# A change to a kernel

A Trainium2 kernel in Tile. Each change is traced through the code before it is run; then its result is given, and at the end why.

## The inputs

From the reference program:

~~~python
D_MODEL = 1024
BATCH = 1
SEQ = 1024
DEPTH = 1
DEC_BATCH = 8
DEC_SEQ = 4
PAST_LEN = 8192
PAGE_SIZE = 128
LRU_BW = 128
D_RNN = (4 * D_MODEL // 3) // LRU_BW * LRU_BW
LRU_BLOCKS = D_RNN // LRU_BW
CONV_W = 4
LRU_C = 8.0
GLA_HEADS = 4
GLA_DK_TOTAL = D_MODEL // 2
GLA_DV_TOTAL = D_MODEL
GLA_DK = GLA_DK_TOTAL // GLA_HEADS
GLA_DV = GLA_DV_TOTAL // GLA_HEADS
GLA_RANK = 16
GLA_TAU = 16.0
GLA_CHUNK = 16
D_FF = ((8 * D_MODEL // 3 + 255) // 256) * 256
EPS = 1e-6
IN_SIZES = (D_RNN, D_RNN, GLA_DK_TOTAL, GLA_DK_TOTAL, GLA_DV_TOTAL, GLA_DV_TOTAL, GLA_RANK, D_MODEL, D_MODEL)
N_IN = sum(IN_SIZES)
kernel_name = "hybrid_rglru_gla_adaln_decode_step"
_drawn_inputs = setup_inputs
def setup_inputs(seed: int = 0) -> dict:
    key = jax.random.key(seed)
    ks = jax.random.split(key, 32)
    nrm = jax.random.normal
    D = D_MODEL
    u = jax.random.uniform(ks[20], (DEPTH, D_RNN), minval=0.9, maxval=0.999)
    s = u ** (1.0 / LRU_C)
    lru_lambda = jnp.log(s) - jnp.log1p(-s)
    return {
        "x_prompt": nrm(ks[0], (BATCH, SEQ, D)),
        "x_sample": nrm(ks[1], (DEC_BATCH, DEC_SEQ, D)),
        "c_prompt": nrm(ks[2], (BATCH, D)),
        "c_sample": nrm(ks[3], (DEC_BATCH, D)),
        "state_conv": nrm(ks[4], (DEPTH, DEC_BATCH, CONV_W - 1, D_RNN)) * 0.5,
        "state_lru": nrm(ks[5], (DEPTH, DEC_BATCH, D_RNN)) * 0.5,
        "state_gla": nrm(ks[6], (DEPTH, DEC_BATCH, GLA_HEADS, GLA_DK, GLA_DV)) * 0.3,
        "norm1_g": 1.0 + 0.05 * nrm(ks[7], (DEPTH, D)),
        "norm2_g": 1.0 + 0.05 * nrm(ks[8], (DEPTH, D)),
        "ada_w": nrm(ks[9], (DEPTH, D, 6 * D)) * (0.3 * D ** -0.5),
        "ada_b": 0.05 * nrm(ks[10], (DEPTH, 6 * D)),
        "w_in": nrm(ks[11], (DEPTH, D, N_IN)) * D ** -0.5,
        "conv_w": nrm(ks[12], (DEPTH, CONV_W, D_RNN)) * CONV_W ** -0.5,
        "conv_b": 0.02 * nrm(ks[13], (DEPTH, D_RNN)),
        "lru_wa": nrm(ks[14], (DEPTH, LRU_BLOCKS, LRU_BW, LRU_BW)) * LRU_BW ** -0.5,
        "lru_ba": 0.02 * nrm(ks[15], (DEPTH, D_RNN)),
        "lru_wx": nrm(ks[16], (DEPTH, LRU_BLOCKS, LRU_BW, LRU_BW)) * LRU_BW ** -0.5,
        "lru_bx": 0.02 * nrm(ks[17], (DEPTH, D_RNN)),
        "lru_lambda": lru_lambda,
        "gla_wa2": nrm(ks[18], (DEPTH, GLA_RANK, GLA_DK_TOTAL)) * GLA_RANK ** -0.5,
        "gla_ba": 1.0 + 0.1 * nrm(ks[19], (DEPTH, GLA_DK_TOTAL)),
        "gla_norm_g": 1.0 + 0.05 * nrm(ks[21], (DEPTH, GLA_DV_TOTAL)),
        "proj_a": nrm(ks[22], (DEPTH, D_RNN, D)) * D_RNN ** -0.5,
        "proj_b": nrm(ks[23], (DEPTH, GLA_DV_TOTAL, D)) * GLA_DV_TOTAL ** -0.5,
        "w_out": nrm(ks[24], (DEPTH, D, D)) * D ** -0.5,
        "ffn_w1": nrm(ks[25], (DEPTH, D, 2 * D_FF)) * D ** -0.5,
        "ffn_w2": nrm(ks[26], (DEPTH, D_FF, D)) * D_FF ** -0.5,
        "final_g": 1.0 + 0.05 * nrm(ks[27], (D,)),
    }
def setup_inputs(seed=0):
    import zlib
    import numpy as np
    out = dict(_drawn_inputs(seed))
    spreads = {}
    factors = {'norm2_g': 6.706, 'lru_ba': 8.0, 'lru_bx': 7.561, 'gla_norm_g': 8.0}
    for name, (base, spread) in spreads.items():
        noise = np.random.default_rng([zlib.crc32(name.encode()), seed]).standard_normal(out[name].shape)
        drawn = base * np.exp(spread * noise) if base else spread * noise
        out[name] = __import__('jax').numpy.asarray(drawn.astype(out[name].dtype))
    for name, factor in factors.items():
        out[name] = (out[name] * factor).astype(out[name].dtype)
    return out
~~~

## The kernel

This version passes the check below. Parts that the changes do not touch are left out, as marked.

~~~python
from contextlib import ExitStack
import concourse.bass as bass
import concourse.tile as tile
from concourse import mybir
from concourse._compat import with_exitstack
F32 = mybir.dt.float32
F32R = mybir.dt.float32r
I32 = mybir.dt.int32
AF = mybir.ActivationFunctionType
OP = mybir.AluOpType
AX = mybir.AxisListType
PSUM = bass.MemoryType.PSUM
P = 128
D = 1024
KD = 8
NR = 10
NH = 4
NF = 22
NB = 8
TS = 4
HP = 512
NS = NB * TS
WID = (HP, HP + NS)
CHUNKS = ([(0, HP)], [(0, 272), (272, 272)])
LEVELS = (64, 32, 16, 8, 4, 2, 1)
EPS = 1e-6
EARLY = 4
AHEAD = 70
def starts_of(w):
    return [min(i, w - P) for i in range(0, w, P)]
GSPLIT = (6, 5)
V_N1, V_N2, V_ADAB, V_CW, V_CB = 0, 8, 16, 64, 104
V_BA, V_BX, V_LAM, V_GBA, V_GN, V_FG = 114, 124, 134, 144, 148, 156
V_TOT = 164
T_UX, T_UG, T_Q, T_K, T_V, T_R, T_GA, T_GB = 0, 10, 20, 24, 28, 36, 44, 52
def bc(ap, shape):
    return ap.to_broadcast(shape)
@with_exitstack
def hybrid_layer(ctx, tc, I, O):
    nc = tc.nc
    pe, act, dve, pool, sp = nc.tensor, nc.scalar, nc.vector, nc.gpsimd, nc.sync
    cp = ctx.enter_context(tc.tile_pool(name="cp", bufs=1))
    wp = ctx.enter_context(tc.tile_pool(name="wp", bufs=3))
    hp = ctx.enter_context(tc.tile_pool(name="hp", bufs=8))
    sbig = ctx.enter_context(tc.tile_pool(name="sbig", bufs=17))
    xp = ctx.enter_context(tc.tile_pool(name="xp", bufs=8))
    tp = ctx.enter_context(tc.tile_pool(name="tp", bufs=6))
    axp = ctx.enter_context(tc.tile_pool(name="axp", bufs=2, space=PSUM))
    def S(name, dt=F32):
        return sbig.tile([P, 2 * 544], dt, tag="S", name=name)
    def T(name, w=544):
        return tp.tile([P, w], F32, tag="t", name=name)
    def ACC(name):
        return tp.tile([P, 544], F32, tag="acc", name="acc" + name, bufs=2)
    mmp = ExitStack()
    mmk = [0, None]
    def mm_pool(banks):
        mmp.close()
        mmk[:] = banks, mmp.enter_context(tc.tile_pool(name=f"mm{banks}", bufs=6 // banks, space=PSUM))
    def mm(name):
        return mmk[1].tile([P, mmk[0], 512], F32, tag="mm", name=name)
    def ax(name):
        return axp.tile([P, 512], F32, tag="ax", name=name)
    ct = cp.tile([P, KD, 9], F32, name="ct")
    sp.dma_start(ct, I["cT"])
    vec = cp.tile([P, V_TOT], F32, name="vec")
    sp.dma_start(vec, I["vec"])
    ident = cp.tile([P, P], F32, name="ident")
    pool.dma_start(ident, I["ident"])
    lmask = cp.tile([P, 7, 64], F32, name="lmask")
    bmask = cp.tile([P, NB], F32, name="bmask")
    hlru0 = cp.tile([P, NR, NB], F32, name="hlru0")
    sconv = cp.tile([P, NR, NB, 3], F32, name="sconv")
    def load_later():
        for t, src in (lmask, "lmask"), (bmask, "bmask"), (hlru0, "slru"), (sconv, "sconv"):
            sp.dma_start(t, I[src])
    wa2 = cp.tile([P, NH, P], F32R, name="wa2")
    ones = cp.tile([P, 1], F32, name="ones")
    pool.memset(ones, 1.0)
    rmask = cp.tile([P, 544], F32, name="rmask")
# ... lines 81 to 83 left out
    hist = cp.tile([P, NR, 3], F32, name="hist")
    pool.memset(hist, 0.0)
    hlast = cp.tile([P, NR], F32, name="hlast")
    sfin = cp.tile([P, NH, 256], F32, name="sfin")
    tails = cp.tile([P, NR, 36], F32, name="tails")
    mod = cp.tile([P, 48, 9], F32, name="mod")
    gains = cp.tile([P, 4, KD, 9], F32, name="gains")
    shd = cp.tile([P, 2, KD, NB], F32, name="shd")
    def load_raw(src, n, name):
        raw = wp.tile([P, 1024], F32, tag="raw", name=name + "_raw")
        sp.dma_start(raw[:, :n], src)
        return raw
    def load_w(src, n, name):
        raw = load_raw(src, n, name)
        hl = wp.tile([P, 2, 1024], F32R, tag="hl", name=name + "_hl", bufs=3)
        with tc.high_priority(AHEAD):
            act.activation(hl[:, 0, :n], raw[:, :n], AF.Copy)
            dve.tensor_sub(hl[:, 1, :n], raw[:, :n], hl[:, 0, :n].bitcast(F32))
        return hl
    held = {}
    def load_kept(key, src, n, name, last):
        if key in held:
            return held.pop(key)
        hl = load_w(src, n, name)
        if last:
            held[key] = hl
        return hl
    def load_apart(src, name):
        raw = load_raw(src, 1024, name)
        hi, lo = S(name + "_hi", F32R), S(name + "_lo", F32R)
        act.activation(hi[:, :1024], raw, AF.Copy)
        dve.tensor_sub(lo[:, :1024], raw, hi[:, :1024].bitcast(F32))
        return Apart(hi, lo)
    class Apart:
        def __init__(s, *of):
            s.of = of
        def __getitem__(s, at):
            rows, u, cols = at
            return s.of[u][rows, cols]
    def w_in_tile(t, name):
        return load_w(I["w_in"][t], 1024, name)
    def split(dst, src, n):
        act.activation(dst[:, 0:n], src, AF.Copy)
        dve.tensor_sub(dst[:, n:2 * n], src, dst[:, 0:n].bitcast(F32))
    cth = cp.tile([P, KD, 32], F32, name="cth")
# ... lines 129 to 131 left out
    def groups(t, n):
        return t.rearrange("p (j g m) -> p j m g", g=4, m=32)[:, :, 0:n, :]
    def ada_load(cc, k0, k1):
        raws = []
        for kk in range(k0, k1):
            raw = S(f"ada{cc}{kk}")
            sp.dma_start(raw[:, :1024], I["ada_w"][cc, kk])
            raws.append(raw)
        return raws
    def ada_chunk(cc, raws=None):
        ps = ax(f"adaps{cc}")
        for kk in range(0, 4, 2):
            two = raws[kk:kk + 2] if raws else ada_load(cc, kk, kk + 2)
            for g in range(4):
                pe.matmul(ps[32 * g:32 * g + 32, :], cth[:, 2 * kk + g, :], two[g // 2][:, (g % 2) * 512:(g % 2 + 1) * 512],
                          start=(kk == 0), stop=(kk == 2))
            yield 1.0
        row = T(f"adar{cc}")
        act.activation(row[:, :512], ps, AF.Copy)
        tps = ax(f"adat{cc}")
        for i in range(4):
            pe.transpose(tps[:, i * P:(i + 1) * P], row[:, i * P:(i + 1) * P], ident)
        mo = mod[:, 4 * cc:4 * cc + 4, :]
        dve.tensor_reduce(mo, groups(tps, 9), axis=AX.X, op=OP.add)
# ... lines 156 to 159 left out
    def ada_derive(cc, mo):
        ch, j = cc // 2, 4 * (cc % 2)
        if ch in (1, 4):
            g0 = (V_N1 if ch == 1 else V_N2) + j
            dve.scalar_tensor_tensor(gains[:, ch // 4, j:j + 4, :], mo, 1.0, bc(vec[:, g0:g0 + 4].unsqueeze(2), [P, 4, 9]),
                                     op0=OP.add, op1=OP.mult)
        if ch in (0, 3):
            sl = shd[:, ch // 3, j:j + 4, :]
            dve.tensor_sub(sl, mo[:, :, 1:9], bc(mo[:, :, 0:1], [P, 4, NB]))
        if ch in (2, 5):
            dve.tensor_scalar_mul(gains[:, 2 if ch == 2 else 3, j:j + 4, :], mo, 0.5)
    def ada_rest():
        for cc in range(4, 12):
            yield from ada_chunk(cc)
    vh = cp.tile([P, 28], F32, name="vh")
    lw = cp.tile([P, 6, NR], F32, name="lw")
    sp4 = cp.tile([P, NR], F32, name="sp4")
    def derive():
        wraw = S("wa2raw")
        w3 = wraw[:, :NH * P].rearrange("p (h m) -> p h m", m=P)
        pool.dma_start(w3, I["wa2"])
        act.activation(wa2, w3, AF.Copy)
        dve.tensor_sub(wa2[96:112], w3[96:112], wa2[96:112].bitcast(F32))
        dve.tensor_scalar_mul(vh[:, 0:20], vec[:, V_BA:V_BA + 20], 0.5)
# ... lines 184 to 199 left out
    def rsqrt(dst, ssq, n, scale, name):
        w = cp.tile([P, 3, 16], F32, name="rs_" + name, tag="rs", bufs=2)
        a, t = w[:, 0, :n], w[:, 1, :n]
        yi = cp.tile([P, 16], I32, name="ri_" + name, tag="ri", bufs=2)
# ... lines 204 to 212 left out
    def drain(g):
        for _ in g:
            pass
    def chain(*gs):
        for g in gs:
            yield from g
    def weave(g, extra, n):
        for w in g:
            yield w + sum(next(extra, 0.0) for _ in range(n))
    def side(g, extra):
        for w in g:
            next(extra, None)
            yield w
        yield from extra
    def mix(main, fill):
        credit = 0.0
        for want in main:
            credit = min(credit, 3.0) - want
            while credit < 0:
                got = next(fill, None)
                if got is None:
                    break
                credit += got
    class Half:
        def __init__(s, hf):
            s.hf, s.N = hf, WID[hf]
            s.n = "ab"[hf]
            s.whole = (0, s.N, None, None)
            s.parts = [(0, 256, 0, 0), (256, 256, 0, 256)] if hf == 0 else [(0, 272, 0, 0), (272, 272, 1, 0)]
            s.adas = ada_rest() if hf == 0 else iter(())
            s.early = {}
        def ada(s, n):
            return sum(next(s.adas, 0.0) for _ in range(n))
        def pv(s, ps):
            return ps[:, 0, :] if s.hf == 0 else ps[:, :, :272]
        def sv(s, t):
            return t if s.hf == 0 else t.rearrange("p (c n) -> p c n", c=2)
        def cols(s, part):
            return slice(part[0], part[0] + part[1])
        def psv(s, ps, part):
            return s.pv(ps) if part[2] is None else ps[:, part[2], part[3]:part[3] + part[1]]
        def gemm(s, ps, hl, nk, rhs, k0=0, first=True, last=True, part=None, hk=0):
            N = s.N
# ... lines 256 to 259 left out
            for kt in range(nk):
                x = rhs[k0 + kt]
                wh = hl[:, 0, (hk + kt) * P:(hk + kt + 1) * P]
                wl = hl[:, 1, (hk + kt) * P:(hk + kt + 1) * P]
                st, en = first and kt == 0, last and kt == nk - 1
                for o, w, bank, off in pieces:
                    out = ps[:, bank, off:off + w]
                    pe.matmul(out, wh, x[:, o:o + w], start=st, stop=False)
                    pe.matmul(out, wh, x[:, N + o:N + o + w], start=False, stop=False)
                    pe.matmul(out, wl, x[:, o:o + w], start=False, stop=en)
        def ssq_mm(s, ps, src, starts, col0, first, last):
            for i, o in enumerate(starts):
                pe.matmul(ps[:, col0 + i:col0 + i + 1], src[:, o:o + P], ones,
                          start=(first and i == 0), stop=(last and i == len(starts) - 1), skip_group_check=True)
        def spread(s, rstd, w, name):
            starts = starts_of(w)
# ... lines 276 to 278 left out
            for i, st in enumerate(starts):
                n = st + P - done
                o = rps[0][:, done:done + n] if done < HP else rps[1][:, :n]
                pe.matmul(o, bc(rstd[:, i:i + 1], [P, P]), ident[:, P - n:], start=True, stop=True)
                done += n
            rb = T("rb" + name)
            act.activation(rb[:, :min(w, HP)], rps[0][:, :min(w, HP)], AF.Copy)
            if w > HP:
                act.activation(rb[:, HP:w], rps[1][:, :w - HP], AF.Copy)
            return rb
        def add_sq(s, acc, x, w, i, name, apart=False):
            if i == 0:
                act.activation(acc[0][:, :w], x, AF.Square)
                return
            sq = T("sq" + name)
            act.activation(sq[:, :w], x, AF.Square)
            if i < KD - 1 or not apart:
                dve.tensor_add(acc[0][:, :w], acc[0][:, :w], sq[:, :w])
            else:
                acc.append(sq)
        def norm(s, acc, w, box, name):
            starts = starts_of(w)
            nt = len(starts)
            ps = ax("nps" + name)
            for i, a in enumerate(acc):
                s.ssq_mm(ps, a, starts, 0, i == 0, i == len(acc) - 1)
            rstd = cp.tile([P, 5], F32, name="rstd" + name, tag="rstd", bufs=2)
            rsqrt(rstd[:, :nt], ps[:, :nt], nt, 1.0 / D, name)
            yield 5
            box.append(s.spread(rstd[:, :nt], w, name))
            yield 1.5
        def modulate(s, hs, xs, rb, part, kts, gslot, sh0, name):
            N = s.N
            o, w = part[0], part[1]
            for kt in kts:
                xn = T(f"xn{name}{kt}")
                g0, b0 = gains[:, gslot, kt, 0:1], mod[:, sh0 + kt, 0:1]
                if o + w > HP:
                    e = HP - o
                    sv = lambda t: t.rearrange("p (b t) -> p b t", t=TS)
                    xv = sv(xs[kt][:, e:w])
                    fx = cp.tile([P, NB, TS], F32, tag="fx", name=f"fm{name}{kt}", bufs=2)
                    dve.tensor_mul(fx, xv, sv(rb[:, e:w]))
                    dve.tensor_mul(fx, fx, bc(gains[:, gslot, kt, 1:9].unsqueeze(2), [P, NB, TS]))
                dve.scalar_tensor_tensor(xn[:, :w], xs[kt], g0, rb[:, :w], op0=OP.mult, op1=OP.mult)
                if o + w > HP:
                    dve.tensor_add(sv(xn[:, e:w]), fx, bc(shd[:, gslot, kt, :].unsqueeze(2), [P, NB, TS]))
                if len(hs) <= kt:
                    hs.append(hp.tile([P, 2 * 544], F32R, tag="h", name=f"h{name}{kt}"))
# ... lines 328 to 332 left out
        def load_x(s):
            N = s.N
            s.xs = []
            s.acc = [ACC("1" + s.n)]
            for i in range(4):
                xt = S(f"x{s.n}{i}")
                sp.dma_start(xt[:, :2 * N], I["x" + s.n][:, i * 2 * N:(i + 1) * 2 * N])
                s.xs += [xt[:, :N], xt[:, N:2 * N]]
            for kt in range(KD):
                s.add_sq(s.acc, s.xs[kt], N, kt, f"1{s.n}{kt}", s.hf == 0)
        def norm1_sum(s):
            s.rb1 = []
            yield from s.norm(s.acc, s.N, s.rb1, "1" + s.n)
        def norm1(s):
            box = s.rb1
            s.h = []
            for q in range(2):
                if s.hf == 0 and q:
                    s.lr_half(0)
                    for i, t in enumerate((T_Q, T_Q + 1, T_K, T_K + 1)):
# ... lines 353 to 355 left out
                        ps = mm(f"early{t}")
                        s.gemm(ps, hl, 4, s.h, 0, True, False)
                        s.early[t] = ps, hl
                    a1 = ada_load(1, 0, 4)
                    yield from ada_chunk(3, a3)
                    yield from ada_chunk(1, a1)
                yield from s.modulate(s.h, s.xs, box[0], s.whole, range(4 * q, 4 * q + 4), 0, 0, "1" + s.n)
        def lr_half(s, q):
            n = s.n
            if q == 0:
# ... lines 366 to 368 left out
                r3 = raw.rearrange("p (k m) -> p k m", m=P)
                act.activation(hl[:, :1024], raw, AF.Copy)
                dve.tensor_sub(w[:, :, 32:48], r3[:, :, 32:48], w[:, :, 32:48].bitcast(F32))
                s.lr_ps = mm("lrps" + n)
            ps, w = s.lr_ps, s.lr_w
            for kt in range(4 * q, 4 * q + 4):
                for ci, (o, wd) in enumerate(CHUNKS[s.hf]):
                    pe.matmul(ps[:, ci, :wd], w[:, kt, :], s.h[kt][:, o:o + wd], start=(kt == 0), stop=False)
                    pe.matmul(ps[:, ci, :wd], w[:, kt, :], s.h[kt][:, s.N + o:s.N + o + wd], start=False, stop=(kt == KD - 1))
        def lr(s):
            n = s.n
            if s.hf:
                s.lr_half(0)
            s.lr_half(1)
            ps = s.lr_ps
            yield 3.5
            s.lrt = tp.tile([P, 544], F32R, tag="acc", name="lrt" + n, bufs=2)
            act.activation(s.sv(s.lrt[:, :s.N]), s.pv(ps), AF.Copy)
            lo = s.sv(s.lrt[64:80, :s.N])
            dve.tensor_sub(lo, s.pv(ps)[64:80], lo.bitcast(F32))
        def proj_h(s, t, name):
            if t in s.early:
                ps, hl = s.early.pop(t)
                s.gemm(ps, hl, 4, s.h, 4, False, True, hk=4)
                return ps
            ps = mm(name)
            s.gemm(ps, w_in_tile(t, name), KD, s.h)
            return ps
        def qk(s, pr, box):
            n, N = f"{s.n}{pr}", s.N
            z, q, k = S("z" + n), S("q" + n), S("k" + n)
            for i in range(2):
                ps = s.proj_h(T_Q + 2 * pr + i, f"qps{n}{i}")
                act.activation(s.sv(q[:, i * N:(i + 1) * N]), s.pv(ps), AF.Copy, scale=float(128 ** -0.5))
                yield 5.2
            for i in range(2):
                h = 2 * pr + i
                ps = mm(f"zps{n}{i}")
                for ci, (o, w) in enumerate(CHUNKS[s.hf]):
                    pe.matmul(ps[:, ci, :w], wa2[:, h, :], s.lrt[:, o:o + w], start=True, stop=True)
                act.activation(s.sv(z[:, i * N:(i + 1) * N]), s.pv(ps), AF.Identity, bias=vec[:, V_GBA + h:V_GBA + h + 1])
            yield 1.8
            for i in range(2):
                ps = s.proj_h(T_K + 2 * pr + i, f"kps{n}{i}")
                act.activation(s.sv(k[:, i * N:(i + 1) * N]), s.pv(ps), AF.Copy)
                yield 5.2
            box += [z, q, k]
        def values(s, pr, vts):
# ... lines 417 to 420 left out
            def tp_(i, c, vt, vs, vf):
                tps = ax(f"vtp{n}{i}{c}")
                for t in range(4):
                    pe.transpose(tps[:, t * P:(t + 1) * P], vf[:, t * P:(t + 1) * P], ident)
                act.activation(vt[:, :1024].rearrange("p (t v) -> p t v", t=4)[:, :, c * P:(c + 1) * P],
                               tps.rearrange("p (t v) -> p t v", t=4), AF.Copy)
                if s.hf:
                    t2 = ax(f"vtq{n}{i}{c}")
                    pe.transpose(t2[:NS, :P], vf[:, HP:], ident)
                    dve.tensor_copy(vs[0][:, c * P:(c + 1) * P], t2[:NS, :P])
                    vr = tp.tile([P, 4, NS], F32R, tag="vr", name=f"vr{n}{i}{c}", bufs=2)
                    dve.tensor_copy(vr[:, 0:3:2, :], bc(vf[:, HP:].unsqueeze(1), [P, 2, NS]))
                    dve.tensor_sub(vr[:, 1:4:2, :], bc(vf[:, HP:].unsqueeze(1), [P, 2, NS]), vr[:, 0:3:2, :].bitcast(F32))
                    t3 = ax(f"vtr{n}{i}{c}")
                    pe.transpose(t3[:, :P], vr.rearrange("p a b -> p (a b)").bitcast(F32), ident)
                    act.activation(vs[1][:, c * P:(c + 1) * P], t3[:, :P], AF.Copy)
            for i in range(2):
                vt = S(f"v{n}{i}")
# ... lines 439 to 444 left out
                for c in range(2):
                    ps = s.proj_h(T_V + 4 * pr + 2 * i + c, f"vps{n}{i}{c}")
                    vf = T(f"vf{n}{i}{c}")
                    act.activation(s.sv(vf[:, :N]), s.pv(ps), AF.Copy)
                    if pend:
                        tp_(*pend)
# ... lines 451 to 453 left out
        def gla(s, pr, z, q, k, vg, vts):
# ... lines 455 to 483 left out
            for i in range(2):
                dps = ax(f"dps{n}{i}")
                for t in range(4):
                    c = i * N + t * P
                    pe.matmul(dps[:, t * P:(t + 1) * P], k[:, c:c + P], q[:, c:c + P], start=True, stop=True)
                dve.tensor_mul(att[:, i * 512:(i + 1) * 512].rearrange("p (t j) -> p t j", t=4),
                               dps.rearrange("p (t j) -> p t j", t=4), bc(ident.unsqueeze(1), [P, 4, P]))
                yield 2
            if s.hf:
                atts = tp.tile([NS, 64], F32, tag="atts", name="atts" + n, bufs=2)
                dps = ax(f"dpss{n}")
                for i in range(2):
                    c = i * N + HP
                    pe.matmul(dps[:NS, i * NS:(i + 1) * NS], k[:, c:c + NS], q[:, c:c + NS], start=True, stop=True)
                dve.tensor_mul(atts.rearrange("p (t j) -> p t j", t=2), dps[:NS, :2 * NS].rearrange("p (t j) -> p t j", t=2),
                               bc(ident[:NS, :NS].unsqueeze(1), [NS, 2, NS]))
                yield 1
            ktt = S("kt" + n)
            def keys():
                for i in range(2):
                    tps = ax(f"ktp{n}{i}")
                    for t in range(4):
                        pe.transpose(tps[:, t * P:(t + 1) * P], ke[:, i * N + t * P:i * N + (t + 1) * P], ident)
                    act.activation(ktt[:, i * 512:(i + 1) * 512], tps, AF.Copy)
            def half(t, u, lim, b):
                return hv(t)[:, :, :lim].rearrange("p h (s two b) -> p h s two b", two=2, b=b)[:, :, :, u, :]
            def lev_a(li):
                b = LEVELS[li]
                w = S(f"w{n}{b}")[:, :W2]
                lim = N if s.hf and b <= 2 else HP
                mid = bc(half(b_, 0, lim, b)[:, :, :, b - 1:b], [P, 2, lim // (2 * b), b])
                dve.tensor_sub(half(w, 0, lim, b), mid, half(b_, 0, lim, b))
                dve.tensor_sub(half(w, 1, lim, b), half(b_, 1, lim, b), mid)
                act.activation(hv(w)[:, :, :lim], hv(w)[:, :, :lim], AF.Exp, scale=1.0 / 16)
                return w, b, lim
            def lev_b(w, b, lim):
                dve.tensor_mul(half(w, 0, lim, b), half(w, 0, lim, b), half(k, 0, lim, b))
                dve.tensor_mul(half(w, 1, lim, b), half(w, 1, lim, b), half(q, 1, lim, b))
            def lev_c(li, w, b, lim):
                sps = ax(f"sps{n}{b}")
                for i in range(2):
                    for t in range(4):
                        c = i * N + t * P
                        up = w[:, c:c + P].rearrange("p (s two b) -> p s two b", two=2, b=b)[:, :, 1, :]
                        nj = 64 if b == 64 else P
                        pe.matmul(sps[:nj, (4 * i + t) * 64:(4 * i + t + 1) * 64], w[:, c:c + nj], up, start=True, stop=True)
                s2 = None
                if lim > HP:
                    s2 = ax(f"sqs{n}{b}")
                    for i in range(2):
                        c = i * N + HP
                        up = w[:, c:c + NS].rearrange("p (s two b) -> p s two b", two=2, b=b)[:, :, 1, :]
                        pe.matmul(s2[:NS, i * 16:(i + 1) * 16], w[:, c:c + NS], up, start=True, stop=True)
                return sps, s2
            def lev_d(li, sps, s2):
                b = LEVELS[li]
                def put(dst, src, nq, nt, w):
                    dst = dst[:nq].rearrange("p (t s two b) -> p t s two b", t=nt, two=2, b=b)[:, :, :, 1, :]
                    msk = bc(lmask[:nq, li, :w].bitcast(I32).unsqueeze(1), [nq, nt, w])
                    dve.copy_predicated(dst, msk.rearrange("p t (s b) -> p t s b", b=b),
                                        src.rearrange("p (t s b) -> p t s b", t=nt, b=b))
                if b == 64:
                    act.activation(att[:64].rearrange("p (t j) -> p t j", t=8)[:, :, 64:], sps[:64].rearrange("p (t j) -> p t j", t=8), AF.Copy)
                else:
                    put(att, sps, P, 8, 64)
# ... lines 549 to 557 left out
                if li == 2:
                    keys()
                if pc:
                    lev_d(li - 1, *pc)
                pc, wa = pn, wn
            lev_d(6, *pc)
            yield 5
            drain(vg)
            nv = 2 if s.hf else 1
            os_ = []
            for i in range(2):
                h = 2 * pr + i
                vt = vts[nv * i]
                po = [mm(f"po{n}{i}{v}")[:, 0] for v in range(2)] if s.hf == 0 else mm(f"po{n}{i}")
                st_prev = sfin[:, h, :] if s.hf else None
                for t in range(4):
                    c = i * N + t * P
                    for v in range(2):
                        o = (po[v] if s.hf == 0 else po[:, v])[:, t * P:(t + 1) * P]
                        pe.matmul(o, vt[:, t * 256 + v * P:t * 256 + (v + 1) * P], att[:, (4 * i + t) * P:(4 * i + t + 1) * P],
                                  start=True, stop=st_prev is None)
                        if st_prev is not None:
                            pe.matmul(o, st_prev[:, v * P:(v + 1) * P], qe[:, c:c + P], start=False, stop=True)
                    ups = ax(f"ups{n}{i}{t}")
                    pe.matmul(ups[:, :256], ktt[:, (4 * i + t) * P:(4 * i + t + 1) * P], vt[:, t * 256:(t + 1) * 256],
                              start=True, stop=True)
                    if t == 3 and s.hf == 0:
                        st = sfin[:, h, :]
                    else:
                        st = tp.tile([P, 256], F32, tag="st", name=f"st{n}{i}{t}", bufs=2)
                    if st_prev is None:
                        dve.tensor_copy(st, ups[:, :256])
                    else:
                        dve.scalar_tensor_tensor(st, st_prev, e0[:, c + P - 1:c + P], ups[:, :256], op0=OP.mult, op1=OP.add)
                    st_prev = st
                    yield 0.5
                yield 3
                ot = S(f"o{n}{i}")
                o3 = hv(ot[:, :W2])
                if s.hf == 0:
                    for v in range(2):
                        act.activation(o3[:, v, :HP], po[v], AF.Copy)
                else:
                    act.activation(o3[:, :, :HP], po, AF.Copy)
                if s.hf:
                    pool.dma_start(O["gla_p"][:, h, :], st_prev)
                    vs = vts[2 * i + 1]
                    kr = tp.tile([P, 4, NS], F32R, tag="vr", name=f"kr{n}{i}", bufs=2)
                    kes = bc(ke[:, i * N + HP:i * N + N].unsqueeze(1), [P, 2, NS])
                    dve.tensor_copy(kr[:, 0:2, :], kes)
                    dve.tensor_sub(kr[:, 2:4, :], kes, kr[:, 0:2, :].bitcast(F32))
                    qt = T(f"qm{n}{i}")
                    qm = qt[:, :NB * NS].rearrange("p (b j) -> p b j", b=NB)
                    dve.memset(qm, 0.0)
                    dve.tensor_copy(qt[:, :NB * 36].rearrange("p (b j) -> p b j", j=36)[:, :, 0:TS],
                                    qe[:, i * N + HP:i * N + N].rearrange("p (b j) -> p b j", j=TS))
                    yield 1
                    tps = ax(f"ktq{n}{i}")
                    pe.transpose(tps[:, :P], kr.rearrange("p a b -> p (a b)").bitcast(F32), ident)
                    kem = S(f"kem{n}{i}", F32R)
                    dve.tensor_mul(kem[:, :1024].rearrange("p (b k) -> p b k", b=NB), bc(tps[:, :P].unsqueeze(1), [P, NB, P]),
                                   bc(bmask.unsqueeze(2), [P, NB, P]))
                    sts = []
                    for g in range(2):
                        s0 = S(f"s0{n}{i}{g}")
                        sp.dma_start(s0[:, :1024], I["sgla"][h, :, g * 1024:(g + 1) * 1024])
                        sts.append(s0)
                    yield 2
                    pos = ax(f"pos{n}{i}")
                    for b in range(NB):
                        g = 32 * (b % 4)
                        pe.matmul(pos[g:g + 32, :256], qm[:, b, :], sts[b // 4][:, (b % 4) * 256:(b % 4 + 1) * 256], start=(b < 4),
                                  stop=(3 < b < 7), skip_group_check=True)
                    pe.matmul(pos[96:128, :256], atts[:, i * NS:(i + 1) * NS], vs[0], start=False, stop=True, skip_group_check=True)
                    osb = T(f"osb{n}{i}")[:, :256]
                    act.activation(osb, pos[:, :256], AF.Copy)
                    for b in range(0, NB, 2):
                        ups = ax(f"upt{n}{i}{b}")
                        for d in range(2):
                            pe.matmul(ups[:, d * 256:(d + 1) * 256], kem[:, (b + d) * P:(b + d + 1) * P], vs[1], start=True, stop=True)
                        for d in range(2):
                            sv = sts[(b + d) // 4][:, ((b + d) % 4) * 256:((b + d) % 4 + 1) * 256]
                            ec = i * N + HP + (b + d) * TS + TS - 1
                            dve.scalar_tensor_tensor(sv, sv, e0[:, ec:ec + 1], ups[:, d * 256:(d + 1) * 256], op0=OP.mult, op1=OP.add)
                        yield 1
                    pot = ax(f"pot{n}{i}")
                    for v in range(2):
                        pe.transpose(pot[:, v * P:(v + 1) * P], osb[:, v * P:(v + 1) * P], ident)
                    dve.tensor_reduce(o3[:, :, HP:], groups(pot[:, :256], NS), axis=AX.X, op=OP.add)
                    for g in range(2):
                        pool.dma_start(O["gla_s"][h, :, g * 1024:(g + 1) * 1024], sts[g][:, :1024])
                os_.append(ot)
            s.os_ += os_
            accs = []
            for i in range(2):
                sq = S(f"osq{n}{i}")
                act.activation(sq[:, :W2], os_[i][:, :W2], AF.Square)
                ac = T(f"oac{n}{i}")
                dve.tensor_add(ac[:, :N], sq[:, :N], sq[:, N:W2])
                accs.append(ac)
            s.oacc = accs
        def head_norm(s, pr):
            n, N, accs = f"{s.n}{pr}", s.N, s.oacc
            os_ = s.os_[2 * pr:2 * pr + 2]
            starts = starts_of(N)
            nt = len(starts)
            ps = ax("ops" + n)
            for i in range(2):
                s.ssq_mm(ps, accs[i], starts, i * nt, i == 0, i == 1)
            rstd = cp.tile([P, 10], F32, name="orstd" + n, tag="orstd", bufs=2)
            rsqrt(rstd[:, :2 * nt], ps[:, :2 * nt], 2 * nt, 1.0 / 256, "o" + n)
            yield 6
            for i in range(2):
                rb = s.spread(rstd[:, i * nt:(i + 1) * nt], N, f"o{n}{i}")
                o3 = os_[i][:, :2 * N].rearrange("p (v n) -> p v n", v=2)
                dve.tensor_mul(o3, o3, bc(rb[:, :N].unsqueeze(1), [P, 2, N]))
                yield 3
        def r_tiles(s):
            N = s.N
            s.sr = []
            for j in range(8):
                ps = s.proj_h(T_R + j, f"rps{s.n}{j}")
                tr = xp.tile([P, 544], F32, tag="X", name=f"sr{s.n}{j}")
                act.activation(s.sv(tr[:, :N]), s.pv(ps), AF.Tanh, scale=0.5)
                dve.scalar_tensor_tensor(s.sv(tr[:, :N]), s.sv(tr[:, :N]), 1.0, s.pv(ps), op0=OP.add, op1=OP.mult)
                s.sr.append(tr)
                yield 5.2
        def y_b_tiles(s):
            N = s.N
            s.y_b = []
            for j in range(8):
                tr = s.sr[j]
                dve.scalar_tensor_tensor(tr[:, :N], s.os_[j // 2][:, (j % 2) * N:(j % 2 + 1) * N], vh[:, 20 + j:21 + j], tr[:, :N],
                                         op0=OP.mult, op1=OP.mult)
                y = S(f"yb{s.n}{j}", F32R)
                split(y, tr[:, :N], N)
                s.y_b.append(y)
        def lru_x(s, nb):
            N, n = s.N, f"{s.n}{nb}"
            ps = s.proj_h(T_UX + nb, "uxps" + n)
            buf = T("ub" + n, 576)
            if s.hf == 0:
                act.activation(buf[:, 3:3 + HP], ps[:, 0, :], AF.Copy)
            else:
                act.activation(buf[:, 3:275], ps[:, 0, :272], AF.Copy)
                act.activation(buf[:, 275:515], ps[:, 1, :240], AF.Copy)
                sb = buf[:, 515:571].rearrange("p (b t) -> p b t", t=7)
                act.activation(sb[:, :, 3:7], ps[:, 1, 240:272].rearrange("p (b t) -> p b t", t=TS), AF.Copy)
                pool.tensor_copy(sb[:, :, 0:3], sconv[:, nb])
            pool.tensor_copy(buf[:, 0:3], hist[:, nb])
            if s.hf == 0:
                pool.tensor_copy(hist[:, nb], buf[:, HP:HP + 3])
            else:
                pool.tensor_copy(tails[:, nb, 0:3], buf[:, HP:HP + 3])
                pool.tensor_copy(tails[:, nb, 4:28].rearrange("p (b t) -> p b t", t=3), sb[:, :, 4:7])
            cv = T("cv" + n, 576)
            cw = lambda i: vec[:, V_CW + i * NR + nb:V_CW + i * NR + nb + 1]
            L = HP if s.hf == 0 else 568
            xc = T("xc" + n)
            act.activation(cv[:, :L], buf[:, 0:L], AF.Identity, scale=cw(0), bias=vec[:, V_CB + nb:V_CB + nb + 1])
            for i in (1, 2):
                dve.scalar_tensor_tensor(cv[:, :L], buf[:, i:i + L], cw(i), cv[:, :L], op0=OP.mult, op1=OP.add)
            dve.scalar_tensor_tensor(xc[:, :HP], buf[:, 3:3 + HP], cw(3), cv[:, :HP], op0=OP.mult, op1=OP.add)
            if s.hf:
                dve.scalar_tensor_tensor(xc[:, HP:].rearrange("p (b t) -> p b t", t=TS), sb[:, :, 3:7], cw(3),
                                         cv[:, 512:568].rearrange("p (b t) -> p b t", t=7)[:, :, 3:7], op0=OP.mult, op1=OP.add)
            return xc
        def lru_gate(s, nb, m, xc):
            N, n = s.N, f"{s.n}{nb}"
            gw = load_raw(I["lru_w"][nb], 256, "lw" + n)
            g1, g2 = mm("g1" + n), mm("g2" + n)
            for g, c in (g1, 0), (g2, P):
                for o, w, bank, off in [(0, HP, 0, 0)] if s.hf == 0 else s.parts:
                    pe.matmul(g[:, bank, off:off + w], gw[:, c:c + P], xc[:, o:o + w], start=True, stop=True)
            tr, ti = T("tr" + n), T("ti" + n)
            act.activation(s.sv(tr[:, :N]), s.pv(g1), AF.Tanh, scale=0.5, bias=vh[:, nb:nb + 1])
            act.activation(s.sv(ti[:, :N]), s.pv(g2), AF.Tanh, scale=0.5, bias=vh[:, 10 + nb:11 + nb])
            dve.scalar_tensor_tensor(ti[:, :N], ti[:, :N], 1.0, xc[:, :N], op0=OP.add, op1=OP.mult)
            a = S("la" + n)
            s4 = sp4[:, nb:nb + 1]
            act.activation(a[:, :N], tr[:, :N], AF.Exp, scale=s4, bias=s4)
            act.activation(tr[:, :N], tr[:, :N], AF.Tanh, scale=s4, bias=s4)
            act.activation(m, a[:, :N], AF.Square)
            dve.scalar_tensor_tensor(m, m, 1.0, tr[:, :N], op0=OP.add, op1=OP.mult)
            return a, ti
        def lru_g(s, nb, beta, a, ti):
            N, n = s.N, f"{s.n}{nb}"
            ps = s.proj_h(T_UG + nb, "ugps" + n)
            gg = T("gg" + n)
            act.activation(s.sv(gg[:, :N]), s.pv(ps), AF.Square)
            dve.scalar_tensor_tensor(s.sv(gg[:, :N]), s.sv(gg[:, :N]), 1.0 / 0.044715, s.pv(ps), op0=OP.add, op1=OP.mult)
            act.activation(gg[:, :N], gg[:, :N], AF.Tanh, scale=0.7978845608028654 * 0.044715)
            dve.scalar_tensor_tensor(s.sv(gg[:, :N]), s.sv(gg[:, :N]), 1.0, s.pv(ps), op0=OP.add, op1=OP.mult)
            dve.tensor_mul(ti[:, :N], ti[:, :N], beta)
            if s.hf:
                a0, b0 = a[:, HP:544:TS], ti[:, HP:544:TS]
                t8 = cp.tile([P, NB], F32, tag="t8", name="t8" + n, bufs=2)
                dve.tensor_mul(t8, a0, hlru0[:, nb])
                dve.tensor_add(b0, b0, t8)
                dve.memset(a0, 0.0)
            hh = a[:, 544:544 + N]
            dve.tensor_tensor_scan(hh, a[:, :N], ti[:, :N], hlast[:, nb:nb + 1] if s.hf else 0.0, op0=OP.mult, op1=OP.add)
            if s.hf == 0:
                pool.tensor_copy(hlast[:, nb:nb + 1], hh[:, HP - 1:HP])
            else:
                pool.tensor_copy(tails[:, nb, 3:4], hh[:, HP - 1:HP])
                pool.tensor_copy(tails[:, nb, 28:36], hh[:, HP + TS - 1:544:TS])
            dve.scalar_tensor_tensor(gg[:, :N], hh, 0.5, gg[:, :N], op0=OP.mult, op1=OP.mult)
            ya = S("ya" + n, F32R)
            split(ya, gg[:, :N], N)
            s.y_a[nb] = ya
        def lru(s):
            N = s.N
            xs, ms, gs = {}, {}, {}
            def gate(nb):
                if nb % 2 == 0:
                    ms[nb // 2] = tp.tile([P, 2 * 544], F32, tag="m2t", name=f"lm{s.n}{nb}", bufs=1)
                m2 = ms[nb // 2]
                gs[nb] = s.lru_gate(nb, m2[:, (nb % 2) * N:(nb % 2 + 1) * N], xs.pop(nb))
                if nb % 2:
                    act.activation(m2[:, :2 * N], m2[:, :2 * N], AF.Sqrt, scale=-0.25)
            def out(nb):
                s.lru_g(nb, ms[nb // 2][:, (nb % 2) * N:(nb % 2 + 1) * N], *gs.pop(nb))
            for b in range(5):
                xs[2 * b] = s.lru_x(2 * b)
                yield 5.2
                if b:
                    out(2 * b - 2)
                    yield 5.2
                xs[2 * b + 1] = s.lru_x(2 * b + 1)
                yield 5.2
                if b:
                    out(2 * b - 1)
                    yield 5.2
                gate(2 * b)
                yield 1.3
                gate(2 * b + 1)
                yield 1.3
            yield 5
            out(8)
            yield 5.2
            out(9)
            yield 5.2
        def merge_b(s):
            N = s.N
            s.mb = []
            for j in range(KD):
                n = f"{s.n}{j}"
                ps = s.proj_h(T_GB + j, "gbps" + n)
                tg = T("gb" + n)
                act.activation(s.sv(tg[:, :N]), s.pv(ps), AF.Tanh, scale=0.5)
                yield 5.2
                p2 = mm("pbps" + n)
                s.gemm(p2, load_w(I["proj_b"][j], 1024, "pb" + n), 8, s.y_b)
                m = xp.tile([P, 544], F32, tag="X", name="mb" + n)
                dve.scalar_tensor_tensor(s.sv(m[:, :N]), s.sv(tg[:, :N]), 1.0, s.pv(p2), op0=OP.add, op1=OP.mult)
                s.mb.append(m)
                yield 5.2
        def merge_a(s):
            N, mb = s.N, s.mb
            s.m = []
            for j in range(KD):
                n = f"{s.n}{j}"
                ps = s.proj_h(T_GA + j, "gaps" + n)
                tg = T("ga" + n)
                act.activation(s.sv(tg[:, :N]), s.pv(ps), AF.Tanh, scale=0.5)
                p2 = mm("paps" + n)
                s.gemm(p2, load_w(I["proj_a"][2 * j], 640, "pa0" + n), 5, s.y_a, 0, True, False)
                s.gemm(p2, load_w(I["proj_a"][2 * j + 1], 640, "pa1" + n), 5, s.y_a, 5, False, True)
                dve.scalar_tensor_tensor(s.sv(tg[:, :N]), s.sv(tg[:, :N]), 1.0, s.pv(p2), op0=OP.add, op1=OP.mult)
                dve.tensor_add(tg[:, :N], tg[:, :N], mb[j][:, :N])
                m = S("m" + n, F32R)
                split(m, tg[:, :N], N)
                s.m.append(m)
        def residual(s, dst, ps, slot, j, src, part, name):
            o, w = part[0], part[1]
            d = dst[:, s.cols(part)]
            pv = s.psv(ps, part)
            tv = (lambda t: s.sv(t)) if part[2] is None else (lambda t: t)
            smp = o + w > HP
            if smp and part[2] is not None:
                e = HP - o
                dve.scalar_tensor_tensor(d[:, :e], pv[:, :e], gains[:, slot, j, 0:1], src[:, :e], op0=OP.mult, op1=OP.add)
                fx = cp.tile([P, NB, TS], F32, tag="fx", name="fx" + name, bufs=2)
                sv = lambda t: t[:, e:w].rearrange("p (b t) -> p b t", t=TS)
                dve.tensor_mul(fx, sv(pv), bc(gains[:, slot, j, 1:9].unsqueeze(2), [P, NB, TS]))
                dve.tensor_add(sv(d), fx, sv(src))
                return
            if smp:
                fx = cp.tile([P, NB, TS], F32, tag="fx", name="fx" + name, bufs=2)
                dve.tensor_mul(fx, ps[:, 1, 240:272].rearrange("p (b t) -> p b t", t=TS),
                               bc(gains[:, slot, j, 1:9].unsqueeze(2), [P, NB, TS]))
                dve.tensor_add(fx, fx, src[:, HP - o:w].rearrange("p (b t) -> p b t", t=TS))
            dve.scalar_tensor_tensor(tv(d), pv, gains[:, slot, j, 0:1], tv(src[:, :w]), op0=OP.mult, op1=OP.add)
            if smp:
                dve.tensor_copy(dst[:, HP:].rearrange("p (b t) -> p b t", t=TS), fx)
        def out_proj(s, part, acc):
            o, w = part[0], part[1]
            for q in range(KD):
                j = q if o == 0 else KD - 1 - q
                n = f"{s.n}{o}{j}"
                xt = T("xr" + n)
                sp.dma_start(xt[:, :w], I["x" + s.n][:, j * s.N + o:j * s.N + o + w])
                ps = mm("wops" + n)
                s.gemm(ps, load_kept(("wo", j), I["w_out"][j], 1024, "wo" + n, o == 0 and j >= KD - 3), 8, s.m, part=part)
                if o == 0:
                    s.x.append(xp.tile([P, 544], F32, tag="X", name="xm" + n))
                with tc.high_priority(AHEAD):
                    s.residual(s.x[j], ps, 2, j, xt, part, "w" + n)
                    s.add_sq(acc, s.x[j][:, o:o + w], w, q, "2" + n)
                yield w * 24 / 2400.0
        def norm2(s, part, acc):
            box = []
            yield from s.norm(acc, part[1], box, f"2{s.n}{part[0]}")
            xs = [t[:, s.cols(part)] for t in s.x]
            for _ in s.modulate(s.h2, xs, box[0], part, range(KD), 1, 24, f"2{s.n}{part[0]}"):
                yield 0.8
        def pair(s, f, part, a):
            n = f"{s.n}{f}{part[2]}{part[0]}"
            whole = part[2] is None
            gp = None if whole else part
            ti = (lambda t: s.sv(t)) if whole else (lambda t: t)
            o, w = part[0], part[1]
            p1 = mm("f1ps" + n)
            fr = not whole and o == 0
            s.gemm(p1, load_kept(("f1", f), I["ffn1"][2 * f], 1024, "f1" + n, fr and f == EARLY - 1), 8, s.h2, part=gp)
            yield w * 24 / 2400.0
            tg = T("ft" + n)[:, :w]
            v1 = s.psv(p1, part)
            act.activation(ti(tg), v1, AF.Tanh, scale=0.5)
            dve.scalar_tensor_tensor(ti(tg), ti(tg), 1.0, v1, op0=OP.add, op1=OP.mult)
            p2 = mm("f2ps" + n)
            s.gemm(p2, load_kept(("f2", f), I["ffn1"][2 * f + 1], 1024, "f2" + n, fr and f >= EARLY - 2), 8, s.h2, part=gp)
            dve.tensor_mul(ti(tg), ti(tg), s.psv(p2, part))
            hi, lo = a[:, o:o + w], a[:, s.N + o:s.N + o + w]
            act.activation(hi, tg, AF.Copy)
            dve.tensor_sub(lo, tg, hi.bitcast(F32))
            yield w * 24 / 2400.0
        def ffn1_first(s, part, n):
            for f in range(n) if part[0] == 0 else range(n - 1, -1, -1):
                if part[0] == 0:
                    s.act.append(S(f"fa{s.n}{f}", F32R))
                yield from s.pair(f, part, s.act[f])
        def ffn1(s, g, f0=0):
            if f0 == 0:
                s.act = []
            for f in range(11 * g + f0, 11 * g + 11):
                a = S(f"fa{s.n}{f}", F32R)
                yield from s.pair(f, s.whole, a)
                s.act.append(a)
# ... lines 908 to 984 left out
    A, B = Half(0), Half(1)
# ... lines 986 to 989 left out
    def occupy(src, n):
        for _ in range(n):
            pe.matmul(idle, src[:, :P], src[:, :512], start=True, stop=True, skip_group_check=True)
    occupy(zero, 10)
    A.load_x()
# ... lines 995 to 1029 left out
_OUTS = {
# ... lines 1031 to 1033 left out
def _tiles(w):
    import numpy as np
    k, n = w.shape
    return np.ascontiguousarray(w.reshape(k // P, P, n // P, P).transpose(2, 1, 0, 3).reshape(n // P, P, k))
def _feat(x):
    import numpy as np
    t, f = x.shape
    return x.T.reshape(f // P, P, t).transpose(1, 0, 2)
def _pack(inp):
# ... lines 1043 to 1045 left out
    a = {}
    xp, xs = f["x_prompt"][0], f["x_sample"].reshape(NS, D)
    a["xa"] = c(_feat(xp[:HP]).reshape(P, -1))
    a["xb"] = c(_feat(np.concatenate([xp[HP:], xs], 0)).reshape(P, -1))
    a["cT"] = c(_feat(np.concatenate([f["c_prompt"], f["c_sample"]], 0)))
    col = lambda v: v.reshape(-1, P).T
# ... lines 1052 to 1057 left out
    a["w_in"] = _tiles(np.concatenate([w[:, :o[6]], w[:, o[7]:]], 1))
    wl = np.zeros((P, KD, P), np.float32)
    wl[:, :, 0:16] = w[:, o[6]:o[7]].reshape(KD, P, 16).transpose(1, 0, 2)
    for o in (32, 64, 96):
        wl[:, :, o:o + 16] = wl[:, :, 0:16]
    a["w_lr"] = wl.reshape(P, KD * P)
    wa2 = np.zeros((P, NH, P), np.float32)
    wa2[0:16] = f["gla_wa2"][0].reshape(16, NH, P)
# ... lines 1066 to 1087 left out
def kernel(**inputs):
# ... lines 1089 to 1091 left out
    arrays = _pack(inputs)
    nc = _bacc.Bacc("TRN2", target_bir_lowering=False, num_devices=1)
    I = {k: nc.dram_tensor("in_" + k, v.shape, F32, kind="ExternalInput").ap() for k, v in arrays.items()}
    O = {k: nc.dram_tensor("out_" + k, s, F32, kind="ExternalOutput").ap() for k, s in _OUTS.items()}
# ... lines 1096 to 1113 left out
~~~

## The check

Each version is built for the chip and then run in the instruction-level simulator with its race detector on. The run must end, and the outputs must be finite and agree with the reference within bounds. A version can fail by a data race, a semaphore race, a deadlock, NaN or inf, wrong values, a read of memory that it has not written, or a refusal by the build. The simulator fills memory that was never written with NaN and refuses most reads of bytes that still belong to an earlier tile. Tile gives a tile its slot at its first write; tiles of one tag take their slots in the order in which the code first writes them, while other ready work may be reordered; a deadlock over slots is found when the kernel is built.

## Change 1, to the kernel above

~~~diff
--- before.py
+++ after.py
@@ -725,10 +725,19 @@
         def lru_gate(s, nb, m, xc):
             N, n = s.N, f"{s.n}{nb}"
             gw = load_raw(I["lru_w"][nb], 256, "lw" + n)
+            gs = tp.tile([P, 512], F32R, tag="gs", name="gs" + n, bufs=1)
+            split(gs, gw[:, :256], 256)
+            xh, xl = (tp.tile([P, 544], F32R, tag="t", name=u + n) for u in ("xh", "xl"))
+            act.activation(xh[:, :N], xc[:, :N], AF.Copy)
+            dve.tensor_sub(xl[:, :N], xc[:, :N], xh[:, :N].bitcast(F32))
             g1, g2 = mm("g1" + n), mm("g2" + n)
             for g, c in (g1, 0), (g2, P):
+                wh, wl = gs[:, c:c + P], gs[:, 256 + c:256 + c + P]
                 for o, w, bank, off in [(0, HP, 0, 0)] if s.hf == 0 else s.parts:
-                    pe.matmul(g[:, bank, off:off + w], gw[:, c:c + P], xc[:, o:o + w], start=True, stop=True)
+                    out = g[:, bank, off:off + w]
+                    pe.matmul(out, wh, xh[:, o:o + w], start=True, stop=False)
+                    pe.matmul(out, wh, xl[:, o:o + w], start=False, stop=False)
+                    pe.matmul(out, wl, xh[:, o:o + w], start=False, stop=True)
             tr, ti = T("tr" + n), T("ti" + n)
             act.activation(s.sv(tr[:, :N]), s.pv(g1), AF.Tanh, scale=0.5, bias=vh[:, nb:nb + 1])
             act.activation(s.sv(ti[:, :N]), s.pv(g2), AF.Tanh, scale=0.5, bias=vh[:, 10 + nb:11 + nb])
~~~

### Trace

1. One hunk, in `lru_gate`:
- New `gs`, [P, 512] F32R, tag "gs", bufs=1, filled by `split(gs, gw[:, :256], 256)`.
- New `xh`, `xl`, [P, 544] F32R, tag "t" of pool `tp` (bufs=6), written from `xc` by ACT and DVE.
- Each single gate matmul into `g1`/`g2` (tag "mm") becomes three, reading `gs`, `xh`, `xl` instead of `gw`, `xc`.

2. Are the `gs` columns right? `split` writes hi to `dst[:, 0:256]` and lo to `dst[:, 256:512]`. For c=0, `wh` is 0:128 and `wl` is 256:384. For c=128, `wh` is 128:256 and `wl` is 384:512. All 512 columns are written before any read. With bufs=1, the `gs` of gate nb+1 waits only on the matmuls of gate nb, which need nothing from gate nb+1.

3. Are the operands legal? ACT Copy into F32R followed by `tensor_sub` with a bitcast is the form `split` uses, SBUF to SBUF, all from partition 0. Both matmul operands are F32R in SBUF. `xc[:, :N]` is fully written: `xc[:, :HP]` always, and `xc[:, HP:]` when hf=1 (N=544).

4. Accumulation. For hf=0 there is one group per tile, bank 0, 512 columns. For hf=1 the parts (0,272,0,0) and (272,272,1,0) use banks 0 and 1. The Trainium skill, "PSUM — Partial Sum Buffer", states that a first matmul clears the written-bits of its own bank only. Each group ends before the next starts, so no partial sum is lost. hi·hi + hi·lo + lo·hi is the product `gemm` forms.

5. Space. Tag "t" is already sized for 576 F32 (`T("ub"+n, 576)`), so 544 F32R adds nothing. `gs` adds 2048 bytes per partition. The full total cannot be formed, since some allocations are left out (back, branches, finish, values), and the growth is small.

6. Do six "t" slots suffice? First, the tiles alive on entry to `gate(2b)`. `lru_x` leaves only `xc`; `buf` and `cv` die inside it. `out(2b-2)` and `out(2b-1)` run before `gate(2b)` and release the older `ti` tiles and `gg`. So b=0 enters with xc0, xc1, and b=2 and b=4 enter likewise with two `xc` tiles.

7. `gate(0)` by hand. Writing xh0 makes 3 and xl0 makes 4. The matmuls into g1 and g2 are the last readers of xh0 and xl0, and they need only `gs`, `xh`, `xl` and the two mm tiles. tr0 makes 5 and ti0 makes 6 at worst. xh0 and xl0 release after the matmuls without needing any further "t" slot. xc0 releases at `dve.scalar_tensor_tensor(ti..., xc...)`, tr0 at the last `scalar_tensor_tensor(m, ...)`. xc1 and ti0 remain.

8. `gate(1)`. Entry holds xc1 and ti0; xh1, xl1, tr1, ti1 bring the worst case to 6 again. ti0 stays until `out(0)`, which runs after `lru_x(2)`. There ti0, ti1, buf, cv, xc2 make 5, unchanged by the diff.

9. Step 8 counts the worst case; the count that decides deadlock is the number that must be alive together. At the matmuls: xc(2b), xc(2b+1), xh, xl is 4 in the even gate; ti(2b), xc(2b+1), xh, xl is 4 in the odd gate. After them: two carried tiles plus tr, ti is 4, as before the change. Slots come from a free pool at first write, so tr and ti can wait for xh and xl to release. The required peak of 4 stays under the 5 that `lru_x` already needs.

10. Interleaved work. `mix` and `weave` run other generators at the yields, and these can hold "t" tiles across a yield (`tg` in `merge_b`, `vf` in `values`, `qt`, `osb`). The pairing is in lines left out. `lru_gate` contains no yield, so foreign tiles held during it are the ones held before the change, and step 9 shows the need inside it is still 4. Up to two foreign tiles fit, the same margin as before.

11. PSUM coupling. g1 frees after the tr activation, g2 after the ti activation. Could the matmuls wait on an mm slot while xh, xl block tr? tr is written only after g1's matmuls. g2's slot needed no "t" tile of this gate before. If g2 has to wait for g1, tr must be written while xh and xl live, making 5. With 6 // banks at least 3 mm slots, that needs at least two foreign mm tiles held (`po` in `gla` is two for hf=0); then 5 plus one foreign tile still fits.

12. Engine neighbours. The added ACT instructions are Copy, listed in every table set by the Trainium skill, "ScalarE: Activation LUTs". No waits are removed; Tile orders `gw`→`gs`→matmul by data dependence.

13. Weighing. No certain fault appears. The riskiest new access is the first write of `xh`/`xl` into tag "t"; it is closed by their last readers, ending with `pe.matmul(out, wl, xh[:, o:o + w], start=False, stop=True)`, coming before ti needs a slot. A slot deadlock under interleaving and a shortage of 2 KiB of SBUF remain possible, in that order, though neither follows from the printed lines. The forecast is a pass.

Verdict before the run: it passes the check (chance of passing: 62 in 100).

### Result

The version passed the check.

## Why change 1 passed

A near version deadlocked:

~~~text
DeadlockException: Deadlock detected!
Tile laa9_3308 (needed by I-3309, InstActivation from kernel.py::126) is waiting for a slot of tag 'S' of pool 'sbig' (bufs=17); all of that tag's slots are held by laa8_3284, yaa0_2161, yaa1_2274, yaa2_2510, yaa3_2624, yaa4_2820, yaa5_2934, yaa6_3130, yaa7_3244, yba0_2286, yba1_2290, yba2_2294, yba3_2298, yba4_2302, yba5_2306, yba6_2310, yba7_2314.
Tile pba6_raw_3510 (needed by I-3511, InstDMACopy from kernel.py::94) is waiting for a slot of tag 'raw' of pool 'wp' (bufs=3); all of that tag's slots are held by gbpsa6_raw_3478, lwa9_raw_3304, ugpsa9_raw_3436.
[cut]
~~~

From that version to this one:

~~~diff
--- before.py
+++ after.py
@@ -726,9 +726,9 @@
             N, n = s.N, f"{s.n}{nb}"
             gw = load_raw(I["lru_w"][nb], 256, "lw" + n)
-            gs = gw[:, 256:768].bitcast(F32R)
+            gs = tp.tile([P, 512], F32R, tag="gs", name="gs" + n, bufs=1)
             split(gs, gw[:, :256], 256)
-            a = S("la" + n)
-            xs = a.bitcast(F32R)
-            split(xs, xc[:, :N], N)
+            xh, xl = (tp.tile([P, 544], F32R, tag="t", name=u + n) for u in ("xh", "xl"))
+            act.activation(xh[:, :N], xc[:, :N], AF.Copy)
+            dve.tensor_sub(xl[:, :N], xc[:, :N], xh[:, :N].bitcast(F32))
             g1, g2 = mm("g1" + n), mm("g2" + n)
             for g, c in (g1, 0), (g2, P):
@@ -736,11 +736,12 @@
                 for o, w, bank, off in [(0, HP, 0, 0)] if s.hf == 0 else s.parts:
                     out = g[:, bank, off:off + w]
-                    pe.matmul(out, wh, xs[:, o:o + w], start=True, stop=False)
-                    pe.matmul(out, wh, xs[:, N + o:N + o + w], start=False, stop=False)
-                    pe.matmul(out, wl, xs[:, o:o + w], start=False, stop=True)
+                    pe.matmul(out, wh, xh[:, o:o + w], start=True, stop=False)
+                    pe.matmul(out, wh, xl[:, o:o + w], start=False, stop=False)
+                    pe.matmul(out, wl, xh[:, o:o + w], start=False, stop=True)
             tr, ti = T("tr" + n), T("ti" + n)
             act.activation(s.sv(tr[:, :N]), s.pv(g1), AF.Tanh, scale=0.5, bias=vh[:, nb:nb + 1])
             act.activation(s.sv(ti[:, :N]), s.pv(g2), AF.Tanh, scale=0.5, bias=vh[:, 10 + nb:11 + nb])
             dve.scalar_tensor_tensor(ti[:, :N], ti[:, :N], 1.0, xc[:, :N], op0=OP.add, op1=OP.mult)
+            a = S("la" + n)
             s4 = sp4[:, nb:nb + 1]
             act.activation(a[:, :N], tr[:, :N], AF.Exp, scale=s4, bias=s4)
~~~

The weak place is tag "S" (bufs=17) at the last gate of half a. The near version's message lists the holders as laa8, yaa0–yaa7 and yba0–yba7: 1 + 8 + 8 = 17. laa8 cannot free first, because `out(8)` reads the Sqrt of `m2`, which needs laa9. The ya tiles wait for `merge_a`. So laa9 waits for the yb tiles, which every `proj_b` gemm of `merge_b` reads.

In the near version the gate matmuls read `xs = a.bitcast(F32R)`, so they waited for laa9. `gs = gw[:, 256:768]` kept lwa9_raw alive until those matmuls ran, and pba6_raw found all three "raw" slots held. The other two holders were likely stuck behind `g1`. The check's rule is that tiles of one tag are first written in code order, so later "mm" tiles queue behind it. The message is cut before naming them.

Here the matmuls read `xh`, `xl` from tag "t" and `gs` from its own tag, and `a = S("la" + n)` is first written by the Exp after them. The raw tile frees after `split`, and `g1`/`g2` free after `tr`/`ti`. `merge_b` can therefore finish and release the yb tiles. The original kernel had the same protection: its matmuls read `gw` and `xc`, never `a`. On the chip: not run.

The trace in hindsight. One sentence of step 11 is false in the case that step goes on to treat: if `g2` has to wait for `g1`, its slot needed `tr`, a "t" tile of this gate, before the change too, since `g1` frees only after the `tr` activation. Steps 7 and 9 decided it: the matmuls need only `gs`, `xh`, `xl` and two mm tiles, and at these matmuls four "t" tiles of `lru` must live together against six slots.

The trace did not count tag "S", where the near version found all 17 slots held. Step 7's release of tr0 depends on an "S" slot for `a`, which the step did not note.

Step 5 (space total), step 10 (foreign tiles) and step 11 (the `banks` value, and `po` being held during a gate) rested on left-out lines. The result settles both doubts of step 13 for this build: no slot deadlock, and the 2048 bytes of `gs` fit.

To carry over. When a change adds staging tiles for matmul operands in a kernel with interleaved generators, check which tag each comes from, and whether the matmuls now wait on a slot of a tag that can be full. Then check which weight-load and PSUM slots stay held during that wait, and whether the work that frees the full tag needs them.
